# Block-diagonal score products for the HGRN level and same-token matmuls

A Trainium2 kernel in raw Bass, reviewed for correctness before it was run.

## The reference

~~~python
import jax, jax.numpy as jnp
from jax import lax
import numpy as np
import math
D_MODEL = 1024
BATCH = 1
SEQ = 512
DEPTH = 1
HG_HEADS = 8
HG_DK = 128
HG_DV = D_MODEL // HG_HEADS
HG_CHUNK = 64
RET_HEADS = 8
RET_DV = D_MODEL // RET_HEADS
RET_DK = RET_DV // 2
RET_CHUNK = 128
ROPE_BASE = 10000.0
EPS = 1e-6
HG_Q = HG_HEADS * HG_DK
HG_V = HG_HEADS * HG_DV
RET_Q = RET_HEADS * RET_DK
RET_V = RET_HEADS * RET_DV
SPLITS = [HG_Q, HG_Q, HG_V, HG_V, RET_Q, RET_Q, RET_V, RET_V, D_MODEL, D_MODEL]
D_IN = sum(SPLITS)
def rms_norm(x, g):
    xf = x.astype(jnp.float32)
    y = xf * lax.rsqrt(jnp.mean(xf * xf, axis=-1, keepdims=True) + EPS)
    return (y * g.astype(jnp.float32)).astype(x.dtype)
def head_rms_norm(o, g):
    H, d = o.shape[-2], o.shape[-1]
    y = o * lax.rsqrt(jnp.mean(o * o, axis=-1, keepdims=True) + EPS)
    y = y * g.astype(jnp.float32).reshape(H, d)
    return y.reshape(o.shape[0], o.shape[1], H * d)
def rotary(t, pos):
    dk = t.shape[-1]
    inv_freq = 1.0 / (ROPE_BASE ** jnp.linspace(0.0, 1.0, dk // 2, dtype=jnp.float32))
    ang = pos.astype(jnp.float32)[:, None] * inv_freq[None, :]
    cos = jnp.cos(ang)[None, :, None, :]
    sin = jnp.sin(ang)[None, :, None, :]
    t1, t2 = t[..., : dk // 2], t[..., dk // 2:]
    return jnp.concatenate([t1 * cos - t2 * sin, t1 * sin + t2 * cos], axis=-1)
def hgrn2_chunkwise(q, fpre, v, lb):
    B, L, H, dk = q.shape
    dv = v.shape[-1]
    C = HG_CHUNK
    N = L // C
    q = jax.nn.silu(q)
    lbh = lb.astype(jnp.float32).reshape(H, dk)
    f = lbh + (1.0 - lbh) * jax.nn.sigmoid(fpre)
    k = 1.0 - f
    logf = jnp.log(f)
    def to_chunks(t):
        return t.reshape(B, N, C, H, t.shape[-1]).transpose(1, 0, 3, 2, 4)
    mask = jnp.tril(jnp.ones((C, C), dtype=bool))[:, :, None]
    def step(S, inp):
        qc, kc, lfc, vc = inp
        b = jnp.cumsum(lfc, axis=2)
        inter = jnp.einsum('bhtd,bhde->bhte', qc * jnp.exp(b), S)
        diff = b[:, :, :, None, :] - b[:, :, None, :, :]
        decay = jnp.exp(jnp.where(mask, diff, -jnp.inf))
        A = jnp.einsum('bhtsd,bhsd->bhts', qc[:, :, :, None, :] * decay, kc)
        intra = jnp.einsum('bhts,bhse->bhte', A, vc)
        b_last = b[:, :, -1:, :]
        S_new = jnp.exp(b_last[:, :, 0, :])[..., None] * S + jnp.einsum(
            'bhsd,bhse->bhde', kc * jnp.exp(b_last - b), vc)
        return S_new, inter + intra
    S0 = jnp.zeros((B, H, dk, dv), jnp.float32)
    _, o = lax.scan(step, S0, (to_chunks(q), to_chunks(k), to_chunks(logf), to_chunks(v)))
    return o.transpose(1, 0, 3, 2, 4).reshape(B, L, H, dv)
def retention_chunkwise(q, k, v):
    B, L, H, dk = q.shape
    dv = v.shape[-1]
    C = RET_CHUNK
    N = L // C
    log_gamma = jnp.log(1.0 - jnp.exp2(-5.0 - jnp.arange(H, dtype=jnp.float32)))
    k = k * (dk ** -0.5)
    qc = q.reshape(B, N, C, H, dk).transpose(0, 3, 1, 2, 4)
    kc = k.reshape(B, N, C, H, dk).transpose(0, 3, 1, 2, 4)
    vc = v.reshape(B, N, C, H, dv).transpose(0, 3, 1, 2, 4)
    idx = jnp.arange(C, dtype=jnp.float32)
    rel = idx[:, None] - idx[None, :]
    Dm = jnp.where(rel >= 0, jnp.exp(log_gamma[:, None, None] * jnp.maximum(rel, 0.0)), 0.0)
    scores = jnp.einsum('bhnid,bhnjd->bhnij', qc, kc) * Dm[:, None]
    intra = jnp.einsum('bhnij,bhnje->bhnie', scores, vc)
    zeta = jnp.exp(log_gamma[:, None] * (C - 1.0 - idx))
    chunk_state = jnp.einsum('bhnjd,bhnje->bhnde', kc * zeta[:, None, :, None], vc)
    chunk_decay = jnp.exp(log_gamma * C)[None, :, None, None]
    def step(R, s):
        return chunk_decay * R + s, R
    R0 = jnp.zeros((B, H, dk, dv), jnp.float32)
    _, R_prev = lax.scan(step, R0, chunk_state.transpose(2, 0, 1, 3, 4))
    R_prev = R_prev.transpose(1, 2, 0, 3, 4)
    xi = jnp.exp(log_gamma[:, None] * (idx + 1.0))
    cross = jnp.einsum('bhnid,bhnde->bhnie', qc * xi[:, None, :, None], R_prev)
    return (intra + cross).transpose(0, 2, 3, 1, 4).reshape(B, L, H, dv)
def first_inputs(seed: int = 0) -> dict:
    key = jax.random.key(seed)
    ks = jax.random.split(key, 12)
    f32 = jnp.float32
    x = jax.random.normal(ks[0], (BATCH, SEQ, D_MODEL), f32)
    c = jax.random.normal(ks[1], (BATCH, D_MODEL), f32)
    norm_g = 1.0 + 0.05 * jax.random.normal(ks[2], (DEPTH, D_MODEL), f32)
    w_ada = 0.5 * D_MODEL ** -0.5 * jax.random.normal(ks[3], (DEPTH, D_MODEL, 3 * D_MODEL), f32)
    b_ada = 0.02 * jax.random.normal(ks[4], (DEPTH, 3 * D_MODEL), f32)
    w_in = D_MODEL ** -0.5 * jax.random.normal(ks[5], (DEPTH, D_MODEL, D_IN), f32)
    hg_lb_logits = 0.5 * jax.random.normal(ks[6], (DEPTH + 1, HG_Q), f32)
    hg_norm_g = 1.0 + 0.05 * jax.random.normal(ks[7], (DEPTH, HG_V), f32)
    ret_norm_g = 1.0 + 0.05 * jax.random.normal(ks[8], (DEPTH, RET_V), f32)
    w_out = D_MODEL ** -0.5 * jax.random.normal(ks[9], (DEPTH, D_MODEL, D_MODEL), f32)
    final_g = 1.0 + 0.05 * jax.random.normal(ks[10], (D_MODEL,), f32)
    return {"x": x, "c": c, "norm_g": norm_g, "w_ada": w_ada, "b_ada": b_ada,
            "w_in": w_in, "hg_lb_logits": hg_lb_logits, "hg_norm_g": hg_norm_g,
            "ret_norm_g": ret_norm_g, "w_out": w_out, "final_g": final_g}
def first_block(x, c, norm_g, w_ada, b_ada, w_in, hg_lb_logits, hg_norm_g, ret_norm_g, w_out, final_g):
    B, L, D = x.shape
    pos = jnp.arange(L, dtype=jnp.int32)
    lower_bounds = jnp.cumsum(jax.nn.softmax(hg_lb_logits.astype(jnp.float32), axis=0), axis=0)
    offsets = np.cumsum([0] + SPLITS)[1:-1].tolist()
    for layer in range(DEPTH):
        mod = jax.nn.silu(c) @ w_ada[layer] + b_ada[layer]
        shift, scale, gate = jnp.split(mod[:, None, :], 3, axis=-1)
        h = rms_norm(x, norm_g[layer]) * (1.0 + scale) + shift
        proj = h @ w_in[layer]
        (hq, hf, hi, hz, rq, rk, rv, rz, ga, gb) = jnp.split(proj, offsets, axis=-1)
        f32 = jnp.float32
        oA = hgrn2_chunkwise(hq.astype(f32).reshape(B, L, HG_HEADS, HG_DK),
                             hf.astype(f32).reshape(B, L, HG_HEADS, HG_DK),
                             hi.astype(f32).reshape(B, L, HG_HEADS, HG_DV),
                             lower_bounds[layer])
        uA = head_rms_norm(oA, hg_norm_g[layer]) * jax.nn.silu(hz.astype(f32))
        qB = rotary(rq.astype(f32).reshape(B, L, RET_HEADS, RET_DK), pos)
        kB = rotary(rk.astype(f32).reshape(B, L, RET_HEADS, RET_DK), pos)
        oB = retention_chunkwise(qB, kB, rv.astype(f32).reshape(B, L, RET_HEADS, RET_DV))
        uB = head_rms_norm(oB, ret_norm_g[layer]) * jax.nn.silu(rz.astype(f32))
        m = (jax.nn.sigmoid(ga.astype(f32)) * uA + jax.nn.sigmoid(gb.astype(f32)) * uB).astype(x.dtype)
        x = x + gate * (m @ w_out[layer])
    return rms_norm(x, final_g)
DEPTH_2 = 2
N_A_LAYERS = DEPTH_2 // 2
N_B_LAYERS = DEPTH_2 - N_A_LAYERS
CONV_WIDTH = 31
HEAD_DIM = 64
N_HEADS = D_MODEL // HEAD_DIM
N_KV_HEADS = N_HEADS // 4
GROUP = N_HEADS // N_KV_HEADS
WINDOW = 128
BLOCK = 128
N_BUCKETS = 32
MAX_DISTANCE = 128
D_FF = -(-8 * D_MODEL // (3 * 256)) * 256
NEG_INF = -1e30
def rmsnorm(x, g):
    xf = x.astype(jnp.float32)
    xf = xf * lax.rsqrt(jnp.mean(xf * xf, axis=-1, keepdims=True) + EPS)
    return (xf * g.astype(jnp.float32)).astype(x.dtype)
def layernorm(x, g, b):
    xf = x.astype(jnp.float32)
    mu = jnp.mean(xf, axis=-1, keepdims=True)
    var = jnp.mean(jnp.square(xf - mu), axis=-1, keepdims=True)
    y = (xf - mu) * lax.rsqrt(var + EPS) * g.astype(jnp.float32) + b.astype(jnp.float32)
    return y.astype(x.dtype)
def swiglu_ffn(x, w_up, w_down):
    gate, up = jnp.split(x @ w_up, 2, axis=-1)
    return (jax.nn.silu(gate) * up) @ w_down
def conformer_conv(x, w_pw1, b_pw1, w_dw, b_dw, ln_g, ln_b, w_pw2, b_pw2):
    a = jax.nn.glu(x @ w_pw1 + b_pw1, axis=-1)
    y = lax.conv_general_dilated(
        a, w_dw[:, None, :].astype(a.dtype), window_strides=(1,),
        padding=((CONV_WIDTH - 1, 0),),
        dimension_numbers=('NWC', 'WIO', 'NWC'),
        feature_group_count=D_MODEL) + b_dw
    y = jax.nn.silu(layernorm(y, ln_g, ln_b))
    return y @ w_pw2 + b_pw2
def t5_causal_bucket(dist):
    max_exact = N_BUCKETS // 2
    d = jnp.maximum(dist, 0)
    log_ratio = jnp.log(jnp.maximum(d, 1).astype(jnp.float32) / max_exact) / math.log(MAX_DISTANCE / max_exact)
    large = max_exact + (log_ratio * (N_BUCKETS - max_exact)).astype(jnp.int32)
    large = jnp.minimum(large, N_BUCKETS - 1)
    return jnp.where(d < max_exact, d, large)
def banded_sink_attention(q, k, v, sinks, rel_bias):
    B, S = q.shape[0], q.shape[1]
    nb = S // BLOCK
    qb = q.reshape(B, nb, BLOCK, N_KV_HEADS, GROUP, HEAD_DIM)
    kb = k.reshape(B, nb, BLOCK, N_KV_HEADS, HEAD_DIM)
    vb = v.reshape(B, nb, BLOCK, N_KV_HEADS, HEAD_DIM)
    pad = ((0, 0), (1, 0), (0, 0), (0, 0), (0, 0))
    k_band = jnp.concatenate([jnp.pad(kb, pad)[:, :-1], kb], axis=2)
    v_band = jnp.concatenate([jnp.pad(vb, pad)[:, :-1], vb], axis=2)
    s = jnp.einsum('bnqhgd,bnkhd->bnhgqk', qb, k_band,
                   preferred_element_type=jnp.float32) * (HEAD_DIM ** -0.5)
    qi = jnp.arange(BLOCK, dtype=jnp.int32)
    kj = jnp.arange(2 * BLOCK, dtype=jnp.int32)
    dist = qi[:, None] + BLOCK - kj[None, :]
    in_window = (dist >= 0) & (dist < WINDOW)
    bias = rel_bias.astype(jnp.float32)[t5_causal_bucket(dist)]
    bias = jnp.transpose(bias, (2, 0, 1)).reshape(N_KV_HEADS, GROUP, BLOCK, 2 * BLOCK)
    key_pos = (jnp.arange(nb, dtype=jnp.int32)[:, None] - 1) * BLOCK + kj[None, :]
    mask = in_window[None, :, :] & (key_pos >= 0)[:, None, :]
    s = jnp.where(mask[None, :, None, None], s + bias, NEG_INF)
    sink = sinks.astype(jnp.float32).reshape(N_KV_HEADS, GROUP, 1, 1)
    m = jnp.maximum(jnp.max(s, axis=-1, keepdims=True), sink)
    p = jnp.exp(s - m)
    probs = p / (jnp.sum(p, axis=-1, keepdims=True) + jnp.exp(sink - m))
    o = jnp.einsum('bnhgqk,bnkhd->bnqhgd', probs.astype(v.dtype), v_band)
    return o.reshape(B, S, N_HEADS * HEAD_DIM)
def second_inputs(seed: int = 0) -> dict:
    key = jax.random.key(seed)
    ks = jax.random.split(key, 24)
    f32 = jnp.float32
    D, HD, KVD = D_MODEL, N_HEADS * HEAD_DIM, N_KV_HEADS * HEAD_DIM
    nrm = lambda k, shape, scale: jax.random.normal(k, shape, f32) * scale
    gain = lambda k, shape: 1.0 + 0.05 * jax.random.normal(k, shape, f32)
    return {
        "x": jax.random.normal(ks[0], (BATCH, SEQ, D), f32),
        "norm_mix": gain(ks[1], (DEPTH_2, D)),
        "norm_ffn": gain(ks[2], (DEPTH_2, D)),
        "conv_w_pw1": nrm(ks[3], (N_A_LAYERS, D, 2 * D), D ** -0.5),
        "conv_b_pw1": nrm(ks[4], (N_A_LAYERS, 2 * D), 0.02),
        "conv_w_dw": nrm(ks[5], (N_A_LAYERS, CONV_WIDTH, D), CONV_WIDTH ** -0.5),
        "conv_b_dw": nrm(ks[6], (N_A_LAYERS, D), 0.02),
        "conv_ln_g": gain(ks[7], (N_A_LAYERS, D)),
        "conv_ln_b": nrm(ks[8], (N_A_LAYERS, D), 0.02),
        "conv_w_pw2": nrm(ks[9], (N_A_LAYERS, D, D), D ** -0.5),
        "conv_b_pw2": nrm(ks[10], (N_A_LAYERS, D), 0.02),
        "norm_kv": gain(ks[11], (D,)),
        "w_kv": nrm(ks[12], (D, 2 * KVD), D ** -0.5),
        "w_q": nrm(ks[13], (N_B_LAYERS, D, HD), D ** -0.5),
        "w_o": nrm(ks[14], (N_B_LAYERS, HD, D), HD ** -0.5),
        "sinks": nrm(ks[15], (N_B_LAYERS, N_HEADS), 0.5),
        "rel_bias": nrm(ks[16], (N_BUCKETS, N_HEADS), 0.5),
        "ffn_w_up": nrm(ks[17], (DEPTH_2, D, 2 * D_FF), D ** -0.5),
        "ffn_w_down": nrm(ks[18], (DEPTH_2, D_FF, D), D_FF ** -0.5),
        "norm_final": gain(ks[19], (D,)),
    }
def second_block(x, norm_mix, norm_ffn, conv_w_pw1, conv_b_pw1, conv_w_dw, conv_b_dw,
              conv_ln_g, conv_ln_b, conv_w_pw2, conv_b_pw2, norm_kv, w_kv, w_q, w_o,
              sinks, rel_bias, ffn_w_up, ffn_w_down, norm_final):
    B, S = x.shape[0], x.shape[1]
    h = x
    k_shared = v_shared = None
    for l in range(DEPTH_2):
        if l < N_A_LAYERS:
            i = l
            h = h + conformer_conv(rmsnorm(h, norm_mix[l]), conv_w_pw1[i], conv_b_pw1[i],
                                   conv_w_dw[i], conv_b_dw[i], conv_ln_g[i], conv_ln_b[i],
                                   conv_w_pw2[i], conv_b_pw2[i])
        else:
            if l == N_A_LAYERS:
                kv = rmsnorm(h, norm_kv) @ w_kv
                k_flat, v_flat = jnp.split(kv, 2, axis=-1)
                k_shared = k_flat.reshape(B, S, N_KV_HEADS, HEAD_DIM)
                v_shared = v_flat.reshape(B, S, N_KV_HEADS, HEAD_DIM)
            j = l - N_A_LAYERS
            q = (rmsnorm(h, norm_mix[l]) @ w_q[j]).reshape(B, S, N_HEADS, HEAD_DIM)
            attn = banded_sink_attention(q, k_shared, v_shared, sinks[j], rel_bias)
            h = h + attn @ w_o[j]
        h = h + swiglu_ffn(rmsnorm(h, norm_ffn[l]), ffn_w_up[l], ffn_w_down[l])
    return rmsnorm(h, norm_final)
def setup_inputs(seed=0):
    out = dict(first_inputs(seed))
    for name, value in second_inputs(seed + 1).items():
        if name != "x":
            out[name + "_2"] = value
    return out
def reference(
    x, c, norm_g, w_ada, b_ada, w_in, hg_lb_logits, hg_norm_g, ret_norm_g, w_out, final_g,
    norm_mix_2, norm_ffn_2, conv_w_pw1_2, conv_b_pw1_2, conv_w_dw_2, conv_b_dw_2, conv_ln_g_2,
    conv_ln_b_2, conv_w_pw2_2, conv_b_pw2_2, norm_kv_2, w_kv_2, w_q_2, w_o_2, sinks_2,
    rel_bias_2, ffn_w_up_2, ffn_w_down_2, norm_final_2,
):
    x = first_block(
        x, c, norm_g, w_ada, b_ada, w_in, hg_lb_logits, hg_norm_g, ret_norm_g, w_out, final_g,
    )
    return second_block(
        x, norm_mix_2, norm_ffn_2, conv_w_pw1_2, conv_b_pw1_2, conv_w_dw_2, conv_b_dw_2,
        conv_ln_g_2, conv_ln_b_2, conv_w_pw2_2, conv_b_pw2_2, norm_kv_2, w_kv_2, w_q_2, w_o_2,
        sinks_2, rel_bias_2, ffn_w_up_2, ffn_w_down_2, norm_final_2,
    )
_drawn_inputs = setup_inputs
def setup_inputs(seed=0):
    import zlib
    import numpy as np
    out = dict(_drawn_inputs(seed))
    spreads = {}
    factors = {'norm_g': 3.268,
     'b_ada': 3.12,
     'hg_lb_logits': 7.003,
     'hg_norm_g': 8.0,
     'ret_norm_g': 8.0,
     'conv_b_pw1_2': 3.627,
     'conv_ln_b_2': 3.868,
     'norm_kv_2': 4.274,
     'sinks_2': 8.0}
    for name, (base, spread) in spreads.items():
        noise = np.random.default_rng([zlib.crc32(name.encode()), seed]).standard_normal(out[name].shape)
        drawn = base * np.exp(spread * noise) if base else spread * noise
        out[name] = __import__('jax').numpy.asarray(drawn.astype(out[name].dtype))
    for name, factor in factors.items():
        out[name] = (out[name] * factor).astype(out[name].dtype)
    return out
~~~

## The kernel before

This version passed the check below.

Parts that the change does not touch are left out, as marked.

~~~python
from contextlib import ExitStack
import numpy as np
import concourse.bass as bass
from concourse import mybir
F32 = mybir.dt.float32
F32R = mybir.dt.float32r
I32 = mybir.dt.int32
ACT = mybir.ActivationFunctionType
ALU = mybir.AluOpType
AX_X = mybir.AxisListType.X
P = 128
T = 512
D = 1024
KC = D // P
NT = T // P
SLOTS = 4
EPS = 1e-6
HEADS = 8
PAIRS = HEADS // 2
LEVELS = 7
TINY = 1e-19
RET_DK = 64
ROT_HALF = RET_DK // 2
TAPS = 31
PAD = TAPS - 1
FF_CHUNKS = 22
FF_PARTS = (8, 8, 6)
HALF = KC // 2
TH = T // 2
PAIRED = tuple(c + h * HALF for c in range(HALF) for h in range(2))
AH = 16
KVH = 4
HD = 64
BAND = 256
REACH = 383
NEG = -1e30
ADA_CHUNKS = 2 * KC
DVE_CHUNKS = (0, 2, 3, 4)
POOL_CHUNK = 1
SHARED_CHUNK = 2
SHARED_AT = 29
PART_CHUNK = 4
PART_AT = 16
PE_FIRST = 4
PE_CONV = KC - PE_FIRST
POOL_TAPS_FROM = 6
POOL_TAPS = [(POOL_CHUNK, k) for k in range(TAPS)] + [(SHARED_CHUNK, k) for k in range(SHARED_AT, TAPS)]
TAP_BANKS = (0, 2, 3)
TAP_RUNS = (8, 10, 12, 12, 12, 12, 12)
def tap_schedule():
# ... lines 51 to 53 left out
    for upto in range(1, KC + 1):
        left = sum(stop[c] - done[c] for c in DVE_CHUNKS)
        run = []
        for _ in range(TAP_RUNS[upto - 1] if upto < KC else left):
            new = [c for c in DVE_CHUNKS if c < upto and c not in bank and c not in order]
            if new and free:
                bank[new[0]] = free.pop(0)
                last[new[0]] = -1
            c = min(bank, key=lambda c: last[c])
            run.append((c, done[c], bank[c], done[c] == stop[c] - 1))
            done[c] += 1
# ... lines 65 to 71 left out
TAP_PLAN, TAPS_END = tap_schedule()
FOLD = 4
TAP_SETS = -(-TAPS // FOLD)
GROUP = P // FOLD
SPREAD = (TAP_SETS - 1) * FOLD + T
FIRST_SETS = (PART_AT // FOLD,) + (0,) * (PE_CONV - 1)
GLU = PAD + T + 2
XB_PAD = 200
PAIR_CHUNKS = 20
GATE_CHUNKS = (8, 9)
HEAD_LOW_AFTER = {16: ((0, 0),), 17: ((0, 1),), 20: ((1, 0), (1, 1))}
LOW_ORDER = (3, 4, 5, 6, 7, 12, 10, 11) + tuple(range(13, PAIR_CHUNKS + 3))
def phase_starts():
    sizes = [("pairs", PAIRS * PAIR_CHUNKS), ("w_out", KC), ("pw1", 2 * KC), ("pw2", KC)]
    for layer in range(2):
        if layer == 1:
            sizes += [("kv", 4), ("q", KC), ("w_o", KC)]
        for part, n in enumerate(FF_PARTS):
            sizes += [(f"up{layer}{part}", 2 * n), (f"down{layer}{part}", KC)]
    at, starts = 0, {}
    for name, n in sizes:
# ... lines 93 to 96 left out
START, QUADS = phase_starts()
VEC = {}
# ... lines 99 to 105 left out
VECS = _at
CONSTS = 16 * 4
LN = "natural_log_exp_and_others"
PAIR_STEPS = 29
TURNED = (0, 2, 1, 3)
LAST_LOW = 2
# ... lines 112 to 130 left out
def program(nc, weights, ada_in, xT, x_turned, vec_in, sinks_in, rel_in, ret_tab, lvl_in, eye_in, tri_in, hot_in, ident_in, taps_in,
            rel_scratch, glu_scratch, outT):
    ctx = ExitStack()
    with ctx:
        def sb(name, shape, dt=F32, where=ctx):
            return where.enter_context(nc.sbuf_tensor(name, shape, dt))
        def sem(name):
            return ctx.enter_context(nc.semaphore(name))
# ... lines 139 to 168 left out
        tri = sb("tri", [P, T], where=first)
        lvl_mask = sb("lvl_mask", [P, LEVELS, T // 2], I32, where=first)
        eye_mask = sb("eye_mask", [P, P], I32, where=first)
        lower = sb("lower", [P, KC], where=first)
# ... lines 173 to 183 left out
        mixed = sb("mixed", [P, KC, T], where=first)
        packed = sb("packed", [P, 2, LEVELS, T // 2], where=first)
        q = sb("q", [P, 2, T], where=first)
        key = sb("key", [P, 2, T], where=first)
        cum = sb("cum", [P, 2, T], where=first)
        forget = sb("forget", [P, 2, T], where=first)
# ... lines 190 to 255 left out
        gps = ctx.enter_context(nc.psum_tensor("gps", [P, SLOTS, T], F32))
        aps = ctx.enter_context(nc.psum_tensor("aps", [P, 4, T], F32))
# ... lines 258 to 351 left out
        diff_made = sem("diff_made")
        diff_high = sem("diff_high")
        diff_low = sem("diff_low")
        first_low = sem("first_low")
        product_done = sem("product_done")
        partial_copied = sem("partial_copied")
        scaled = sem("scaled")
        block_high = sem("block_high")
        block_ready = sem("block_ready")
        mix_made = sem("mix_made")
        mix_high = sem("mix_high")
        mix_ready = sem("mix_ready")
        silu_ready = sem("silu_ready")
        ff_ready = sem("ff_ready")
        ff_hi = sem("ff_hi")
        ff_lo = sem("ff_lo")
        half_done = sem("half_done")
        half_added = sem("half_added")
        y_ready = sem("y_ready")
        out_done = sem("out_done")
        def vcol(name, c=0):
            return vec[:, VEC[name] + c:VEC[name] + c + 1]
        def vdyn(name, c):
            return vec[:, bass.ds(c + VEC[name], 1)]
        def view(ap, first, dims):
            return bass.AP(ap.tensor, ap.offset + first, [list(ap.ap[0])] + dims)
        def left(ap, level):
            size, h = P >> level, (P >> level) // 2
            return view(ap, 0, [[size, 2 * P // size], [2 * P + h, 2], [1, h]])
        def right(ap, level):
            size, h = P >> level, (P >> level) // 2
            return view(ap, h, [[size, 2 * P // size], [2 * P - h, 2], [1, h]])
        def middle(ap, level):
            size, h = P >> level, (P >> level) // 2
            return view(ap, h - 1, [[size, 2 * P // size], [2 * P + 1, 2], [0, h]])
        def close(ap, level):
            return ap.rearrange("p (n e h) -> p n e h", e=2, h=(P >> level) // 2)
        spreads = [spread_part] + [spread[:, m] for m in range(PE_CONV - 1)]
        def by_tile(t):
            return t.rearrange("p (g t) -> p g t", t=P)
        small = by_tile(lnv)
        rows_of = bass.AP(aps.ap().tensor, aps.ap().offset, [list(aps.ap().ap[0]), [T + P, NT], [1, P]])
        products = [hbuf[:, 0, :], hbuf[:, 1, :], hbuf[:, 2, :], sq[:, 0, :], sq[:, 1, :]]
        LEVEL_BANKS = ((0, 1), (2, 3), (4, 5), (6,))
        PREP_SPLIT = 2
        RMS_MIX, RMS_FIRST, RMS_LN, RMS_FF0, RMS_ATTN, RMS_FF1, RMS_LAST = range(7)
        SUMS = {}
        USED = {}
        for n in range(7):
            SUMS[n] = SUMS.get(n - 1, 0) + (KC if n == RMS_LN else 1)
            USED[n] = USED.get(n - 1, 0) + (KC - 2 if n - 1 in (RMS_FIRST, RMS_FF0, RMS_ATTN, RMS_FF1) else 0)
        FIRST_SQUARES = [sq[:, 0, :], sq[:, 1, :]] + [hbuf[:, n, :] for n in range(4)]
        HALVES = (slice(0, TH), slice(TH, T))
        LAST_ROWS = [(c, HALVES[0]) for c in range(KC - 2)] + [(c, slice(0, T)) for c in range(KC - 2, KC)] + [(c, HALVES[1]) for c in range(KC - 2)]
        LAST_BANKS = (gps[:, 3, 0:TH], gps[:, 0, TH:])
        X_MIX, X_CONV_IN, X_PW2, X_KV, X_Q = range(5)
        UP_SUM, UP_ROW, GATE_ROW = ((aps[:, 2, 0:TH], gps[:, 2, 0:TH]), (aps[:, 3, 0:TH], gps[:, 3, 0:TH]), (gps[:, 0, :], gps[:, 1, :]))
        UP_ROWS = (aps[:, 2:4, 0:TH], gps[:, 2:4, 0:TH])
        NORM_BANK = gps[:, 1, :]
        MIX_BANKS, BLOCK_BANKS = aps[:, 0:2, :], aps[:, 2:4, :]
        MIX_T2, MIX_T3, MIX_T1, MIX_T4 = (MIX_BANKS[:, n // 2, n % 2 * TH:(n % 2 + 1) * TH] for n in range(4))
        SQUARES = [sq[:, 0, :], sq[:, 1, :]] + [squares[:, n, :] for n in range(5)] + [hbuf[:, 0, :]]
        def staged(f):
            return gps[:, 0:2, :] if f % FF_CHUNKS == 0 else aps[:, 0:2, :]
        def block_bank(c):
            return hbuf[:, 2, :] if c == KC - 2 else BLOCK_BANKS[:, c % 2, :]
        def halves(ap):
            return ap.rearrange("p (a t) -> p a t", a=2)
        def blocks_of(w, s, sums=None):
            a, b = w[:, 2 * s, :], w[:, 2 * s + 1, :]
            made = {} if sums is None else {f"sum{n}": sums[:, s, at, :] for at, n in enumerate((1, 2, 4))}
            return {"w11": a[:, 0:T], "w12": a[:, T:], "diff": b[:, 0:T], "w22": b[:, T:], **made}
        def ff_parts(layer):
            for part, n in enumerate(FF_PARTS):
                yield part, n, layer * FF_CHUNKS + sum(FF_PARTS[:part]), START[f"up{layer}{part}"], START[f"down{layer}{part}"]
        U_LV = (0, 15)
        U_KEYS = 7
        U_SC = (8, 9)
        U_STATE = 10
        U_AV = ((11, 12), (22, 23))
        U_NORM = ((13, 14), (24, 25))
        USES = (7, 7, 6, 6)
        block = ctx.enter_context(nc.Block())
        @block.sync
        def _(sp):
            def load(I, j):
                sp.dma_start(w_raw[:, j, :], weights[bass.ds(I * SLOTS + j, 1)].rearrange("a p c -> p (a c)"))\
                  .then_inc(raw_in[j], 16)
            for c in range(2):
                k = slice(c * KC // 2, (c + 1) * KC // 2)
                sp.dma_start(x0[:, k, :], x_turned.rearrange("(k p) t -> p k t", p=P)[:, k, :]).then_inc(x_in[c], 16)
            for c in range(KC):
# ... lines 444 to 447 left out
            load(0, 3)
            sp.dma_start(lvl_mask[:], lvl_in.rearrange("p (l c) -> p l c", l=LEVELS)).then_inc(consts_in, 16)
            sp.dma_start(eye_mask[:], eye_in).then_inc(consts_in, 16)
            sp.dma_start(tri[:], tri_in).then_inc(consts_in, 16)
# ... lines 452 to 483 left out
            def ffn(layer):
                for part, n, f0, up, down in ff_parts(layer):
                    loads(up, up + 1)
                    for m in range(n // 2):
# ... lines 488 to 498 left out
        def _(pool):
            TT = nc.gpsimd.tensor_tensor
# ... lines 501 to 526 left out
            def tap(i):
                c, k = POOL_TAPS[i]
                pool.wait_ge(product, i + 1)
                if i > 1:
                    pool.wait_ge(tap_added, i - 1)
                if c == SHARED_CHUNK and k == SHARED_AT:
                    pool.wait_ge(conv_done, TAPS_END.index(c) + 1)
                TT(conv[:, c, :], conv[:, c, :], products[(i - 1) % len(products)], ALU.add).then_inc(tap_added, 1)
# ... lines 535 to 578 left out
            def ffn(layer):
                for part, n, f0, up, down in ff_parts(layer):
                    first = 0
                    if part == 0:
                        norm = RMS_FF1 if layer else RMS_FF0
                        add_squares(norm, 1, 5)
# ... lines 585 to 597 left out
        def _(act):
# ... lines 599 to 603 left out
            def ahead(I, j):
                if not isinstance(I, int) or I * SLOTS + j + 3 < QUADS * SLOTS:
                    w_high(I + (j + 3) // SLOTS, (j + 3) % SLOTS)
            def full(I, j):
# ... lines 608 to 652 left out
            with act.Fori(0, PAIRS) as p:
# ... lines 654 to 661 left out
                def decays(e):
                    act.wait_ge(exps_ready, p * 2 + (e + 1))
                    nc.scalar.activation(packed[:], packed[:], ACT.Exp)
                    nc.scalar.activation(hbuf[:, 0, :], hbuf[:, 0, :], ACT.Exp)
                    nc.scalar.activation(hbuf[:, 1, :], cum[:, e, :], ACT.Exp).then_inc(decay_ready, 1)
# ... lines 667 to 793 left out
            def tap_products(first, last):
                for i in range(max(first, 0), max(last, 0)):
                    c, k = POOL_TAPS[i]
                    src, w = glu[:, c, k:k + T], vcol("w_dw", c + k * KC)
                    if k == 0 or k == SHARED_AT and c == SHARED_CHUNK:
                        act.wait_ge(evicted[2 * (c % 2)], START["pw1"] + c // 2 + 2)
                    if k == 0:
# ... lines 801 to 999 left out
            I = START["kv"]
# ... lines 1001 to 1056 left out
        def _(dve):
            own = Steps(dve, dve_own)
            TT, TS, STT = nc.vector.tensor_tensor, nc.vector.tensor_scalar, nc.vector.scalar_tensor_tensor
# ... lines 1060 to 1336 left out
            def residual(phase, n, scale=None, shift=None, build=None, double=False):
# ... lines 1338 to 1351 left out
                for c in range(KC):
                    I, j = START[phase] + c // SLOTS, c % SLOTS
                    if c == KC - 1:
                        chunk_before(c - 1)
                    if n == RMS_LAST and c == KC - 1:
                        half_in(0)
                        break
# ... lines 1359 to 1383 left out
            def taps(plan):
                for c, k, b, last in plan:
                    src, w, bank = glu[:, c, k:k + T], vcol("w_dw", c + k * KC), aps[:, b, :]
                    if k == 0:
                        dve.wait_ge(evicted[2 * (c % 2)], START["pw1"] + c // 2 + 2)
                        before = [n for n, d in enumerate(TAPS_END) if bank_of[d] == b and n < TAPS_END.index(c)]
                        if before:
                            dve.wait_ge(conv_done, before[-1] + 1)
# ... lines 1392 to 1538 left out
            def ffn(layer, hidden_hi, hidden_lo, norm, n_next, build=None):
# ... lines 1540 to 1548 left out
                def hidden_low(f, k, s):
                    dve.wait_ge(ff_hi, f + 1)
                    TT(halves(hidden_lo[:, k, :]), UP_ROWS[s], halves(hidden_hi[:, k, :]).bitcast(F32), ALU.subtract).then_inc(ff_lo, 1)
                    if s == 1:
                        for j in (2, 3):
                            dve.sem_inc(evicted[j], 1)
                for part, n, f0, up, down in ff_parts(layer):
                    for k in range(n):
                        f, I, s = f0 + k, up + k // 2, k % 2
                        if k > 0:
                            gate_and_up(f - 1, up + (k - 1) // 2, 1 - s)
                        if part == 0 and k == 0:
                            dve.wait_ge(sq_used, USED[norm] + KC - 2)
                        if k + 1 < n:
# ... lines 1563 to 1571 left out
                    hidden_low(f, k, s)
                    if part < len(FF_PARTS) - 1:
                        f, I = f + 1, down + KC // SLOTS
                        for c in range(KC):
# ... lines 1576 to 1593 left out
            dve.wait_ge(bias_in, 16)
            def queries(c):
                STT(qT[:, c % 2, :], full(START["q"] + c // SLOTS, c % SLOTS), -HD ** -0.5, rstd[:], ALU.mult, ALU.mult)\
                    .then_inc(evicted[c % SLOTS], 1)
            def attention_min(c):
                for e in range(2):
                    hh = 2 * c + e
                    dve.wait_ge(s_full, hh + 1)
                    for n in range(NT):
                        k = slice(P if n == 0 else 0, BAND)
                        o = (n % 2) * BAND
                        nc.vector.tensor_tensor_reduce(
# ... lines 1606 to 1620 left out
            for c in range(2):
                queries(c)
            for c in range(KC):
                attention_min(c)
# ... lines 1625 to 1627 left out
                if c + 2 < KC:
                    dve.wait_ge(s_full, 2 * c + 2)
                    queries(c + 2)
            attention_low(KC - 1)
            residual_mix(1, "w_o", RMS_FF1, xa_mix)
# ... lines 1633 to 1642 left out
        def _(pe):
# ... lines 1644 to 1646 left out
            def ready(I, j):
                pe.wait_ge(lo_ready[j], I + 2)
                pe.wait_ge(evicted[j], I + 1)
            def dense(I, j, x, blocks=KC, operand=None, part=None):
                k0, k1 = part or (0, blocks)
                if k0 == 0:
                    ready(I, j)
                for k in range(k0, k1):
                    if operand is not None:
                        operand(k)
                    w = slice(k * P, (k + 1) * P)
                    mm(gps[:, j, :], w_hi[:, j, w], x[0][:, k, :], start=k == 0, stop=False)
                    mm(gps[:, j, :], w_hi[:, j, w], x[1][:, k, :], start=False, stop=False)
                    last = mm(gps[:, j, :], w_lo[:, j, w], x[0][:, k, :], start=False, stop=k == blocks - 1)
                if k1 == blocks:
                    last.then_inc(tile_done[j], 1)
            def lead_block(I, slots):
# ... lines 1664 to 1669 left out
            def dense_behind(I, slots, x, high, low):
                for j in slots:
                    for k in range(1, KC):
                        if j == slots[0]:
                            high(k)
                        w = slice(k * P, (k + 1) * P)
                        mm(gps[:, j, :], w_hi[:, j, w], x[0][:, k, :], start=False, stop=False)
                        mm(gps[:, j, :], w_lo[:, j, w], x[0][:, k, :], start=False, stop=False)
# ... lines 1678 to 1683 left out
            def dense_abreast(I, x, high, low):
                for j in range(SLOTS):
                    ready(I, j)
                for k in range(KC):
                    high(k)
                    w = slice(k * P, (k + 1) * P)
                    for j in range(SLOTS):
                        mm(gps[:, j, :], w_hi[:, j, w], x[0][:, k, :], start=k == 0, stop=False)
# ... lines 1692 to 1698 left out
            def dense_tokens(I, j, x):
                ready(I, j)
                ready(I, j + 1)
                for t in range(NT):
                    tok = slice(t * P, (t + 1) * P)
                    out = gps[:, j + t // 2, 2 * (t % 2) * P:2 * (t % 2 + 1) * P]
                    for k in range(KC):
                        w = slice(k * P, (k + 1) * P)
                        wh, wl = w_hi[:, j:j + 2, w], w_lo[:, j:j + 2, w]
                        mm(out, x[0][:, k, tok], wh, start=k == 0, stop=False)
# ... lines 1709 to 1714 left out
            def sum_running(n, double=False, columns=False, bank=aps[:, 0, :], last_square=sq[:, (KC - 1) % 2, :]):
# ... lines 1716 to 1722 left out
                if columns:
                    for t in range(NT):
                        tok = slice(t * P, (t + 1) * P)
                        mm(aps[:, 2, t:t + 1], lnv[:, tok], ones[:, 0:1], start=True, stop=False)
                        last = mm(aps[:, 2, t:t + 1], sq[:, 1, tok], ones[:, 0:1], start=False, stop=True)
# ... lines 1728 to 1740 left out
            mm(aps[:, 0, :], ones[:], FIRST_SQUARES[(KC - 1) % len(FIRST_SQUARES)], start=False, stop=True).then_inc(sum_done, 1)
            def shift_sums(c):
                bank = shift_banks[c % len(shift_banks)]
                pe.wait_ge(ada_loaded[c], 16)
                if c == 2:
                    pe.wait_ge(rstd_ready, RMS_MIX + 1)
                if c >= len(shift_banks):
                    pe.wait_ge(xh_ready, c - len(shift_banks) + 1)
                for k in range(KC):
                    g = k % FOLD
                    last = mm(bank[g * GROUP:(g + 1) * GROUP, 0:P], c_cols[:, k, 0:GROUP], ada_w[:, 2 * c + 1, k * P:(k + 1) * P],
                              start=k < FOLD, stop=k >= KC - FOLD)
                last.then_inc(shift_parts, 1)
            def shift(c):
                pe.wait_ge(shift_copied, c + 1)
                mm(shift_banks[c % len(shift_banks)][:, P:P + 1], shift_rows[:, c % 2, :], fold_col[:], start=True, stop=True).then_inc(shift_full, 1)
            def opening(c, k0, k1):
                dense(START["pairs"], c, xa, operand=x_wait(X_MIX) if c == 0 else None, part=(k0, k1))
            shift_sums(0)
            shift(0)
            shift_sums(1)
            shift(1)
            opening(0, 0, 1)
            done = [1, 0, 0]
            for k in range(2, KC):
                shift_sums(k)
                opening(0, k - 1, k)
                shift(k)
                opening(1, done[1], k)
                done[1] = k
                if k >= 4:
                    opening(2, done[2], k - 1 if k < KC - 1 else k)
                    done[2] = k - 1 if k < KC - 1 else k
            for c in range(3):
                opening(c, KC - 1, KC)
            def pair(p):
                def at(c):
                    return p * (PAIR_CHUNKS // SLOTS) + (START["pairs"] + c // SLOTS)
                def feature(c, k0=0, k1=KC):
                    dense(at(c), c % SLOTS, xa, part=(k0, k1))
                def bank(u):
                    pe.wait_ge(taken[u % 4], p * USES[u % 4] + (u // 4 + 1))
                    return aps[:, u % 4, :]
                def was_taken(u):
                    pe.wait_ge(taken[u % 4], p * USES[u % 4] + (u // 4 + 2))
                def hgrn_levels(e):
                    u = U_LV[e]
                    for n, levels in enumerate(LEVEL_BANKS):
                        if n < 2:
                            pe.wait_ge(prep_done, p * 6 + (3 * e + n + 1))
                        b = bank(u + n)
                        for m, level in enumerate(levels):
                            for a in range(2):
                                tiles = slice(a * P, (a + 1) * P)
                                o = m * T // 2 + a * P
                                last = mm(b[:, o:o + P], packed[:, 0, level, tiles], packed[:, 1, level, tiles],
                                          start=True, stop=True)
                        last.then_inc(bank_full[(u + n) % 4], 1)
                def hgrn_rest(e):
                    u = U_LV[e] + len(LEVEL_BANKS)
                    b = bank(u)
                    for t in range(NT):
                        s = slice(t * P, (t + 1) * P)
                        last = mm(b[:, s], key[:, e, s], q[:, e, s], start=True, stop=True)
                    last.then_inc(bank_full[u % 4], 1)
                    pe.wait_ge(prep_done, p * 6 + (3 * e + 3))
                    turn_keys(u + 1, [k_far[:, n, :] for n in range(3)])
                def turn_keys(u, tiles):
                    b = bank(u)
                    for n, src in enumerate(tiles):
                        last = nc.tensor.transpose(b[:, n * P:(n + 1) * P], src, ident[:])
                    last.then_inc(bank_full[u % 4], 1)
                def values(slot, e, r):
                    return val[:, slot, r, e * P:(e + 1) * P]
                def hgrn_states(e):
                    u = U_LV[e] + 6
                    was_taken(u - 1)
                    for n in range(2):
                        pe.wait_ge(evicted[(4 + n) % SLOTS], at(4 + n) + 2)
                    b = bank(u)
                    for s in range(3):
                        last = mm(b[:, s * P:(s + 1) * P], k_far_tok[:, s, :], values(s, e, 0), start=True, stop=True)
                    last.then_inc(bank_full[u % 4], 1)
                def ret_keys():
                    pe.wait_ge(rot_ready, p * 2 + 2)
                    turn_keys(U_KEYS, [rqk[:, 1, n * P:(n + 1) * P] for n in range(3)])
                def ret_scores():
                    b = [bank(u) for u in U_SC]
                    for s in range(NT):
                        tok = slice(s * P, (s + 1) * P)
                        for e in range(2):
                            rows = slice(e * RET_DK, (e + 1) * RET_DK)
                            last = mm(b[e][:, tok], rqk[rows, 1, tok], rqk[rows, 0, tok], start=True, stop=True)
                            if s == NT - 1:
                                last.then_inc(bank_full[U_SC[e] % 4], 1)
                def ret_states():
                    was_taken(U_KEYS)
                    for n in range(2):
                        pe.wait_ge(evicted[(10 + n) % SLOTS], at(10 + n) + 2)
                    b = bank(U_STATE)
                    for s in range(3):
                        for e in range(2):
                            rows = slice(e * RET_DK, (e + 1) * RET_DK)
                            last = mm(b[rows, s * P:(s + 1) * P], rk_tok[:, s, rows], values(s, e, 1), start=True, stop=True)
                    last.then_inc(bank_full[U_STATE % 4], 1)
                def attend(e, r):
                    u = U_AV[e][r]
                    was_taken(U_LV[e] + 4 if r == 0 else U_SC[e])
                    b = bank(u)
                    for s in range(NT):
                        tok = slice(s * P, (s + 1) * P)
                        within = at_near[:, tok] if r == 0 else at_r[:, e, tok]
                        mm(b[:, tok], values(s, e, r), within, start=s == 0, stop=False)
                    was_taken(U_LV[e] + 6 if r == 0 else U_STATE)
                    for n in range(1, NT):
                        s = TURNED[n]
                        tok = slice(s * P, (s + 1) * P)
                        if r == 0:
                            last = mm(b[:, tok], state[:, n - 1, :], q_far[:, e, s - 1, :], start=False, stop=n == NT - 1)
                        else:
                            rows = slice(e * RET_DK, (e + 1) * RET_DK)
                            last = mm(b[:, tok], ret_state[rows, n - 1, :], rqk[rows, 0, tok], start=False, stop=n == NT - 1)
                    last.then_inc(bank_full[u % 4], 1)
                def head_sum(e, r):
# ... lines 1865 to 1869 left out
                    mm(b, ones_r[:], osq_lo[:, r, :], start=False, stop=True).then_inc(bank_full[u % 4], 1)
                if isinstance(p, int):
                    feature(3)
                    pe.wait_ge(consts_in, CONSTS)
# ... lines 1874 to 1910 left out
            with pe.Fori(1, PAIRS) as p:
                pair(p)
            def layer(phase, x, blocks=KC, operand=None, first=0):
                for c in range(first, KC):
                    dense(START[phase] + c // SLOTS, c % SLOTS, x, blocks, operand if c == 0 else None)
            def layer_then(phase, quads, x, operand, between):
                I = START[phase]
# ... lines 1918 to 1925 left out
            dense_behind(START["w_out"], (0, 1), xa, lambda k: pe.wait_ge(m_hi, k + 1), lambda k: pe.wait_ge(m_lo, k + 1))
            dense(START["w_out"], 2, xa, part=(1, KC))
            layer("w_out", xa, first=3)
            pe.wait_ge(hot_in_sem, 32)
# ... lines 1930 to 1939 left out
            def to_rows(src):
                for g in range(NT):
                    rows = slice(g * GROUP, (g + 1) * GROUP)
                    ins = mm(aps[:, g, g * P:(g + 1) * P], fold[rows, :], src[rows, :], start=True, stop=True)
                return ins
# ... lines 1945 to 1990 left out
            def up_pair(f, I, s, x_mix, lead=None):
                x = {"w11": x_blocks[:, 0], "w12": x_blocks[:, 1], "sum4": x_blocks[:, 2],
                     "sum2": x_mix[:, 0], "diff": x_mix[:, 1], "sum1": x_mix[:, 2], "w22": x_mix[:, 3]}
                def input_made(name, k):
# ... lines 1995 to 1998 left out
                    else:
                        pe.wait_ge(mix_ready, (HALF + 1) * lead + k + 1 + (k == HALF - 1 and name in ("sum1", "w22")))
                def product(name, out, start=False, k0=0, k1=HALF):
                    more = {} if start else {"skip_group_check": True}
                    for k in range(k0, k1):
                        if lead is not None:
                            input_made(name, k)
                        w = slice(k * P, (k + 1) * P)
                        mm(out, highs[s][name][:, w], x[name][:, k, 0, :], start=start and k == 0, stop=not start, **more)
                        mm(out, highs[s][name][:, w], x[name][:, k, 1, :], start=False, stop=not start, **more)
                        last = mm(out, lows[s][name][:, w], x[name][:, k, 0, :], start=False, stop=not start or k == HALF - 1, **more)
# ... lines 2010 to 2039 left out
            def ffn(layer_n, norm, x_mix, hidden):
                for part, n, f0, up, down in ff_parts(layer_n):
                    first = 0
                    if part == 0:
                        up_pair(f0, up, 0, x_mix, lead=layer_n)
                        pe.wait_ge(evicted[1], up + 1)
# ... lines 2046 to 2051 left out
                    ready_k = lambda k: pe.wait_ge(ff_lo, f0 + k + 3)
                    if part < len(FF_PARTS) - 1:
                        with pe.Fori(0, KC // SLOTS) as i:
                            for j in range(SLOTS):
                                dense(i + down, j, hidden, n, ready_k if j == 0 else None)
                    else:
                        for k0, k1 in ((0, n - 1), (n - 1, n)):
                            for j in range(2):
                                dense(down, j, hidden, n, ready_k if j == 0 else None, part=(k0, k1))
                        for c in range(2, KC - layer_n):
                            dense(down + c // SLOTS, c % SLOTS, hidden, n)
            ffn(0, RMS_FF0, xb_mix, xa)
            I = START["kv"]
# ... lines 2065 to 2069 left out
            def band_scores(c):
# ... lines 2071 to 2073 left out
                for n in range(NT):
                    k0 = max(n - 1, 0) * P
                    o = (n % 2) * BAND + (P if n == 0 else 0)
                    for e in range(2):
                        rows = slice(e * HD, (e + 1) * HD)
                        last = mm(aps[:, 2 * e + n // 2, o:(n % 2 + 1) * BAND], qT[rows, c % 2, n * P:(n + 1) * P],
                                  kT[rows, c // 4, k0:(n + 1) * P], start=True, stop=True)
# ... lines 2081 to 2089 left out
            def band_values(c):
                pe.wait_ge(pt_ready, 2 * c + 2)
                for n in range(NT):
                    tiles = [(n, 0)] if n == 0 else [(n - 1, 2 * n - 1), (n, 2 * n)]
                    for m, (kb, x) in enumerate(tiles):
                        for e in range(2):
                            g = 2 * (c // 4) + e
                            last = mm(gps[e * HD:(e + 1) * HD, c % SLOTS, n * P:(n + 1) * P], vtok[:, kb, g * HD:(g + 1) * HD],
                                      pT[:, e, x, :], start=m == 0, stop=m == len(tiles) - 1)
                last.then_inc(o_full, 1)
            def queries(c, k0=0, k1=KC):
                if k0 == 0 and c >= SLOTS:
                    pe.wait_ge(o_lo, c - SLOTS + 1)
                dense(START["q"] + c // SLOTS, c % SLOTS, xa, operand=x_wait(X_Q) if c == 0 else None, part=(k0, k1))
            def out_part(j, k0, k1):
                if k0 == 0:
                    pe.wait_ge(o_lo, SLOTS + j + 1)
                dense(START["w_o"], j, xb, operand=lambda k: pe.wait_ge(o_lo, k + 1), part=(k0, k1))
            for c in range(2):
                queries(c)
            for c in range(KC - 2):
                band_scores(c)
                if c >= 1:
                    band_values(c - 1)
                k0, k1 = (6, 7) if c == 0 else (5, 6)
                queries(c + 2, 0, k0)
                band_probs(c, 0)
                queries(c + 2, k0, k1)
                band_probs(c, 1)
                queries(c + 2, k1, KC)
            c = KC - 2
            band_scores(c)
# ... lines 2122 to 2141 left out
            ffn(1, RMS_FF1, xa_mix, xb)
            def last_half(I, h, k0, k1, blocks=FF_PARTS[-1]):
                for k in range(k0, k1):
                    w = slice(k * P, (k + 1) * P)
                    mm(LAST_BANKS[h], w_hi[:, 3, w], xb_hi[:, k, HALVES[h]], start=k == 0, stop=False)
                    mm(LAST_BANKS[h], w_hi[:, 3, w], xb_lo[:, k, HALVES[h]], start=False, stop=False)
                    last = mm(LAST_BANKS[h], w_lo[:, 3, w], xb_hi[:, k, HALVES[h]], start=False, stop=k == blocks - 1)
                if k1 == blocks:
                    last.then_inc(half_done, 1)
            def sum_before(h):
# ... lines 2152 to 2156 left out
            I = START[f"down1{len(FF_PARTS) - 1}"] + 1
# ... lines 2158 to 2166 left out
def chunk(w):
    blocks = w.shape[0] // P
    out = np.zeros((P, KC * P), np.float32)
    out[:, :blocks * P] = w.reshape(blocks, P, P).transpose(1, 0, 2).reshape(P, blocks * P)
    return out
def head_order():
# ... lines 2173 to 2214 left out
def tap_sets(w_dw):
    taps = np.zeros((FOLD * TAP_SETS, D), np.float32)
    taps[:TAPS] = w_dw
    taps = taps[:, PE_FIRST * P:].reshape(TAP_SETS, FOLD, PE_CONV, FOLD, GROUP)
    packed = taps.transpose(1, 4, 2, 3, 0).reshape(P, PE_CONV * FOLD * TAP_SETS)
    return np.concatenate([packed, np.tile(np.eye(GROUP, dtype=np.float32), (FOLD, 1))], 1)
def token_order():
    tiles = np.arange(T).reshape(NT, P)
    return np.concatenate([tiles[0], tiles[2], tiles[1][::-1], tiles[3][::-1]])
def shape_constants():
    lin = np.linspace(0.0, 1.0, RET_DK // 2, dtype=np.float32)
    inv = (np.float32(1.0) / np.power(np.float32(10000.0), lin)).astype(np.float32)
    ang = (np.arange(T, dtype=np.float32)[:, None] * inv[None, :]).astype(np.float32)
    cos, sin = (np.tile(f(ang.astype(np.float64)).T, (2, 1)) for f in (np.cos, np.sin))
# ... lines 2229 to 2231 left out
    for h in range(HEADS):
        rows = slice((h % 2) * RET_DK, (h % 2 + 1) * RET_DK)
        gamma = 1.0 - 2.0 ** (-5.0 - h)
        tab[h // 2, rows, 0], tab[h // 2, rows, 1] = cos * gamma ** t, sin * gamma ** t
        back = gamma ** (-t) * RET_DK ** -0.5
        tab[h // 2, rows, 2], tab[h // 2, rows, 3] = cos * back, sin * back
    lvl = np.zeros((P, LEVELS, T // 2), np.int32)
    for level in range(LEVELS):
        size, h = P >> level, (P >> level) // 2
        mask = np.zeros((P, 2 * P // size, 2, h), np.int32)
# ... lines 2242 to 2261 left out
def kernel(**inputs):
# ... lines 2263 to 2286 left out
    aps = {k: nc.dram_tensor(f"{k}_dram", v.shape, mybir.dt.from_np(v.dtype), kind="ExternalInput").ap()
           for k, v in arrays.items()}
    scratch = nc.dram_tensor("rel_scratch_dram", (AH, P, REACH + 1), F32, kind="Internal").ap()
    outT = nc.dram_tensor("outT_dram", (D, T), F32, kind="ExternalOutput").ap()
    glu_scratch = nc.dram_tensor("glu_scratch_dram", (PE_CONV, P, GLU), F32, kind="Internal").ap()
# ... lines 2292 to 2295 left out
~~~

## The change

Each level product and same-token product of the HGRN heads computed a full 128×128 tile, although the masks keep only entries near the tile's diagonal. The change computes just the two 64×64 diagonal blocks of each tile, as two matmuls with 64 stationary and 64 moving columns that write PSUM partitions 0–63 and 64–127. The first head of the first pair still computes whole tiles, so that every PSUM byte the masked readers touch has been written once. Block sizes are held in `LEVEL_BLOCK` and `EYE_BLOCK`.

~~~diff
--- before.py
+++ after.py
@@ -393,8 +393,10 @@
         rows_of = bass.AP(aps.ap().tensor, aps.ap().offset, [list(aps.ap().ap[0]), [T + P, NT], [1, P]])
         products = [hbuf[:, 0, :], hbuf[:, 1, :], hbuf[:, 2, :], sq[:, 0, :], sq[:, 1, :]]
         LEVEL_BANKS = ((0, 1), (2, 3), (4, 5), (6,))
         PREP_SPLIT = 2
+        LEVEL_BLOCK = [P // 2] * LEVELS
+        EYE_BLOCK = P // 2
         RMS_MIX, RMS_FIRST, RMS_LN, RMS_FF0, RMS_ATTN, RMS_FF1, RMS_LAST = range(7)
         SUMS = {}
         USED = {}
         for n in range(7):
@@ -1782,8 +1784,14 @@
                     pe.wait_ge(taken[u % 4], p * USES[u % 4] + (u // 4 + 1))
                     return aps[:, u % 4, :]
                 def was_taken(u):
                     pe.wait_ge(taken[u % 4], p * USES[u % 4] + (u // 4 + 2))
+                def blocks(e, b, at, keys, queries, size):
+                    size = P if isinstance(p, int) and e == 0 else size
+                    for g in range(P // size):
+                        part = slice(g * size, (g + 1) * size)
+                        last = mm(b[part, at + g * size:at + (g + 1) * size], keys[:, part], queries[:, part], start=True, stop=True)
+                    return last
                 def hgrn_levels(e):
                     u = U_LV[e]
                     for n, levels in enumerate(LEVEL_BANKS):
                         if n < 2:
@@ -1792,17 +1800,16 @@
                         for m, level in enumerate(levels):
                             for a in range(2):
                                 tiles = slice(a * P, (a + 1) * P)
                                 o = m * T // 2 + a * P
-                                last = mm(b[:, o:o + P], packed[:, 0, level, tiles], packed[:, 1, level, tiles],
-                                          start=True, stop=True)
+                                last = blocks(e, b, o, packed[:, 0, level, tiles], packed[:, 1, level, tiles], LEVEL_BLOCK[level])
                         last.then_inc(bank_full[(u + n) % 4], 1)
                 def hgrn_rest(e):
                     u = U_LV[e] + len(LEVEL_BANKS)
                     b = bank(u)
                     for t in range(NT):
                         s = slice(t * P, (t + 1) * P)
-                        last = mm(b[:, s], key[:, e, s], q[:, e, s], start=True, stop=True)
+                        last = blocks(e, b, t * P, key[:, e, s], q[:, e, s], EYE_BLOCK)
                     last.then_inc(bank_full[u % 4], 1)
                     pe.wait_ge(prep_done, p * 6 + (3 * e + 3))
                     turn_keys(u + 1, [k_far[:, n, :] for n in range(3)])
                 def turn_keys(u, tiles):
~~~

## The check

The check is the build for the chip, then a run in the instruction-level simulator with its race detector on. The run must end, and the outputs must be finite and agree with the reference within bounds. The ways it can end:

A. it passes
B. a data race: two accesses to the same memory (SBUF, PSUM or DRAM) that nothing orders, a PSUM bank conflict among them
C. a semaphore race: a wait that different increments can meet, or an increment or clear that is not ordered with a wait and can change what the wait sees
D. deadlock or hang: instructions wait on each other for ever, whether the build finds the cycle, the simulator stops, or the run times out
E. NaN or inf turns up in an output or on the way
F. wrong values: finite, but they differ from the reference by more than the check allows
G. a read of memory that was never written or still holds another tile's data, or an access out of bounds
H. the build refuses the kernel: no space, an operand or instruction that the hardware rules do not allow, or a check of the builder such as low-precision accumulation
I. the chip stops the program with an error

## The review, before the run

**Do the two blocks hold everything the masks keep?** This is the main risk.
- `left` steps `[[size, 2P//size], [2P+h, 2], [1, h]]` from 0. A key in packed column `n*size + e*h + i` is therefore token `n*size + i` of the first half (e=0), or `2P + n*size + h + i` of the second half (e=1).
- Its position within its tile equals the packed column mod 128, so the output partition is already the key's row of `at_near`.
- `right` packs the matching queries at the same `(n, e, i)`. The wanted entries are therefore squares of side `h` on the diagonal.
- Level 0 has `h` = 64, giving squares 0–63 and 64–127, exactly the two blocks. Level 1 has `h` = 32 and level 6 has `h` = 1. All of these lie aligned inside the 64-blocks.
- Seven levels cover every strictly earlier key in a tile, so `hgrn_rest` supplies only the diagonal through `eye_mask`. `EYE_BLOCK` = 64 contains it.

**Stale or unwritten PSUM.** The off-diagonal 64×64 quarters are no longer written except when `isinstance(p, int) and e == 0`.
- Pair 0, e=0 writes whole tiles. Uses 0, 1 and 2 fill banks 0, 1 and 2 with 512 columns each. Use 3 fills 256 columns of bank 3, and use 4 fills bank 0.
- e=1 starts at use 15, which is bank 3 with 512 columns. Bank 3 was only partly filled by use 3 and by use 7 (384 columns), but use 11 (`attend(0, 0)`) writes all four `tok` slices on 128 partitions.
- Uses 16, 17 and 18 fall on banks 0, 1 and 2, already full. Use 19 is bank 3 again.
- Later trips of `pe.Fori(1, PAIRS)` inherit fully written banks. What is left there is finite, and it lies where the integer masks are zero.
- The consumer's lines are not shown. A predicated copy or a product with a zero mask tolerates finite leftovers alike.

**Written bits.** Every new matmul is `start=True, stop=True`, so it overwrites and leaves no group open. It clears bits only in the quadrants it writes. `attend`, which does accumulate, begins with a `start=True` over 128 output partitions and so clears all four quadrants itself. Reading data whose bit was cleared by a later start was already normal here: four starts per bank were followed by a read of the whole bank.

**Operand legality.** An output on partitions 64–127 with M=64 and K=128 is already used by `ret_states` (`b[rows, s*P:(s+1)*P]`, `rk_tok[:, s, rows]`). The Trainium skill's TensorE page ties the column tile to the output's start partition at multiples of 32, and 0 and 64 qualify. `keys[:, part]` and `queries[:, part]` are unit-step slices, and both operands keep 128 partitions.

**Semaphores.** `blocks` returns the last matmul, and `then_inc(bank_full[...], 1)` stays outside the inner loops. There is still one increment per bank use, and `USES` = (7, 7, 6, 6) is unchanged. The skill's TensorE page says matmuls complete in program order, so the increment on the second block covers the first. No `prep_done` or `taken` wait moved.

**Races.** Writes stay behind `bank(u)`, which waits on `taken`. Stale quarters came from earlier uses already ordered through `bank_full`, the reader and `taken`. Reuse of `packed`, `key` and `q` is guarded as before.

**Python scope.** `blocks` is local to `pair`. Its parameter `at` shadows the function `at` only inside the helper, which does not call it. `size` is reassigned as a parameter. With `size = P` the loop runs once and reproduces the old matmul.

**Numerics.** Each kept element is the same 128-term contraction.

**Least trusted place:** the readers of the level banks, which now receive unrelated numbers off the diagonal and must mask all seven levels.

Chances: A 92%, B 1%, C 1%, D 1%, E 1%, F 2%, G 1%, H 1%, I 0%.

Forecast: A.

## The result

The version passed the check. It also gave the right result on a Trainium2 chip.

## An earlier try

An earlier version of this change read memory that it had not written, or went out of bounds:

~~~text
RuntimeError: Attempt to read data for psum tensor aps (id: 2) accessed memory that's partially uninitialized
~~~

From that version to this one:

~~~diff
--- before.py
+++ after.py
@@ -1779,41 +1779,42 @@
                 def at(c):
                     return p * (PAIR_CHUNKS // SLOTS) + (START["pairs"] + c // SLOTS)
                 def feature(c, k0=0, k1=KC):
                     dense(at(c), c % SLOTS, xa, part=(k0, k1))
                 def bank(u):
                     pe.wait_ge(taken[u % 4], p * USES[u % 4] + (u // 4 + 1))
                     return aps[:, u % 4, :]
                 def was_taken(u):
                     pe.wait_ge(taken[u % 4], p * USES[u % 4] + (u // 4 + 2))
-                def blocks(b, at, keys, queries, size):
+                def blocks(e, b, at, keys, queries, size):
+                    size = P if isinstance(p, int) and e == 0 else size
                     for g in range(P // size):
                         part = slice(g * size, (g + 1) * size)
                         last = mm(b[part, at + g * size:at + (g + 1) * size], keys[:, part], queries[:, part], start=True, stop=True)
                     return last
                 def hgrn_levels(e):
                     u = U_LV[e]
                     for n, levels in enumerate(LEVEL_BANKS):
                         if n < 2:
                             pe.wait_ge(prep_done, p * 6 + (3 * e + n + 1))
                         b = bank(u + n)
                         for m, level in enumerate(levels):
                             for a in range(2):
                                 tiles = slice(a * P, (a + 1) * P)
                                 o = m * T // 2 + a * P
-                                last = blocks(b, o, packed[:, 0, level, tiles], packed[:, 1, level, tiles], LEVEL_BLOCK[level])
+                                last = blocks(e, b, o, packed[:, 0, level, tiles], packed[:, 1, level, tiles], LEVEL_BLOCK[level])
                         last.then_inc(bank_full[(u + n) % 4], 1)
                 def hgrn_rest(e):
                     u = U_LV[e] + len(LEVEL_BANKS)
                     b = bank(u)
                     for t in range(NT):
                         s = slice(t * P, (t + 1) * P)
-                        last = blocks(b, t * P, key[:, e, s], q[:, e, s], EYE_BLOCK)
+                        last = blocks(e, b, t * P, key[:, e, s], q[:, e, s], EYE_BLOCK)
                     last.then_inc(bank_full[u % 4], 1)
                     pe.wait_ge(prep_done, p * 6 + (3 * e + 3))
                     turn_keys(u + 1, [k_far[:, n, :] for n in range(3)])
                 def turn_keys(u, tiles):
                     b = bank(u)
                     for n, src in enumerate(tiles):
                         last = nc.tensor.transpose(b[:, n * P:(n + 1) * P], src, ident[:])
                     last.then_inc(bank_full[u % 4], 1)
                 def values(slot, e, r):
~~~

## Which parts matter

Each of these was run through the same check:

- the change without its part at lines 1796 to 1797 (from `last = mm(b[:, o:o + P], packed[:, 0, level, tiles], packed[:, 1, leve`) of the kernel before: passed the check
- the change without its part at lines 1804 to 1804 (from `last = mm(b[:, s], key[:, e, s], q[:, e, s], start=True, stop=True)`) of the kernel before: passed the check

## Why

Two things had to hold: the two 64×64 blocks must contain every entry the masks keep, and the quarters no longer computed must hold written, finite data when they are read.

**Coverage.** In `left` and `right` the columns of a level run as pairs of runs of length `h = (P >> level) // 2`. A key run meets only the query run with the same `(n, e)`, so the wanted entries are squares of side `h` on the diagonal of the packed tile.
- At level 0, `h` is 64 and the squares are exactly the two blocks. At every deeper level they are smaller and aligned inside them.
- `hgrn_rest` needs only the diagonal that `eye_mask` selects.
- A block of 32 at level 0 would have cut away half of each run's keys for a given query (not run).

**First write.** The earlier try decides this point. It differed only in lacking `size = P if isinstance(p, int) and e == 0 else size` and the parameter `e`. The simulator stopped it with `accessed memory that's partially uninitialized` on `aps`. So at least one reader takes more than the two blocks out of PSUM, and the mask does not stop the read itself.

With the line, the first head of the pair built with a Python integer writes whole tiles:
- Use 0 fills all 512 columns of bank 0, use 1 fills bank 1, use 2 fills bank 2, and use 3 fills 256 columns of bank 3.
- The second head starts at use 15, on bank 3, with 512 columns. Use 3 (256 columns) and use 7 (384 columns) do not write the last 128 themselves, while use 11, `attend(0, 0)`, writes all four `tok` slices over 128 partitions.
- Uses 16 to 19 fall on banks 0, 1, 2 and 3, all full by then. The trips of `pe.Fori(1, PAIRS)` inherit full banks.

Giving the whole tiles to the second head instead would have left the first head's reads as in the earlier try (argued from the uses, not run).

**Leftover numbers.** Later uses leave earlier results in the skipped quarters. Those are finite in the passing run, and the outputs agree with the reference, so the readers' masks discard them. The reader code is among the lines left out.

**Order and counts.** `blocks` returns the last matmul and `then_inc(bank_full[...], 1)` stays outside it, so each use still gives one increment and `USES` still fits. Both blocks are issued behind `bank(u)`, which waits on `taken`. An increment inside the loop over `g` would have come once per matmul, eight times in a use with two levels in two blocks per tile (not run).

**Operands and flags.** The second block writes partitions 64–127 of the same bank. `ret_states` already writes such a slice. Every block matmul starts and stops its own group, so there is no open accumulation to disturb.

**Runs with a part left out.** Whole tiles restored in the levels alone, or in the same-token product alone, also passed. Neither block form depends on the other.

**Not settled.** The tool message names no bank or reader, so the runs do not show which read failed in the earlier try. Nor do they show that the guard is needed in `hgrn_rest`: use 4 lands on bank 0, which use 0 has already filled in the final version.

## On a chip

The chip run was also right, so for these inputs the simulator and the chip both gave the right result. The simulator's refusal of unwritten PSUM has no counterpart there: the Trainium skill's PSUM page says nothing resets PSUM data within a process and a kernel starts with what the previous one left, so a missing first write would go unreported. Whether the halved blocks save time is shown by nothing here.

## The review in hindsight

The review forecast A and was right. The step that decided it was the count under "Stale or unwritten PSUM", which followed each bank from use 0 to use 19. It saw that uses 3 and 7 by themselves fill bank 3 only partly, and went on to "use 11 (`attend(0, 0)`) writes all four `tok` slices on 128 partitions". The earlier try confirms that this was the place to look: without the whole tiles of the first head, the check ended in a read of uninitialized PSUM.

The coverage argument from `left` and `right` also holds. The review stated openly that the readers were not visible and named them as the least trusted place. The matching outputs now support its assumption that finite leftovers are masked away.

## What to carry to other kernels

When a change makes a matmul write less of a PSUM bank because a mask discards the rest, check that the reader's whole footprint has been written once before its first read; in the earlier try the simulator refused a partly unwritten read even though the later version shows the values there are not needed. Count bank uses in order, with columns and partitions, until every bank is full. Then check that the kept entries lie inside the smaller blocks for every level, and that the increment still comes once per bank use.
